# A change to a kernel

A Trainium2 kernel in Tile for eight cores. Each change is traced through the code before it is run; then its result is given, and at the end why.

## The inputs

From the reference program:

~~~python
D_MODEL = 1024
BATCH = 1
SEQ = 1024
DEPTH = 1
HEAD_DIM = 64
ATTN_HEADS = 8
ATTN_KV_HEADS = 2
ATTN_GROUP = ATTN_HEADS // ATTN_KV_HEADS
RET_HEADS = 8
ATTN_WIDTH = ATTN_HEADS * HEAD_DIM
KV_WIDTH = ATTN_KV_HEADS * HEAD_DIM
RET_WIDTH = RET_HEADS * HEAD_DIM
MIX_WIDTH = ATTN_WIDTH + RET_WIDTH
IN_PROJ = ATTN_WIDTH + 2 * KV_WIDTH + 4 * RET_WIDTH
WINDOW = 128
BLOCK = 128
RET_CHUNK = 128
ROPE_THETA = 10000.0
D_FF = -(-8 * D_MODEL // (3 * 256)) * 256
EPS = 1e-6
NEG_INF = -1e30
kernel_name = "hymba_swa_retention_encoder_block"
_drawn_inputs = setup_float32
def setup_float32(seed: int = 0) -> dict:
    key = jax.random.key(0)
    ks = jax.random.split(key, 16)
    f32 = jnp.float32
    nrm = lambda k, shape, fan_in: jax.random.normal(k, shape, f32) * fan_in ** -0.5
    base_decay = np.log(1.0 - 2.0 ** (-5.0 - np.arange(RET_HEADS))).astype(np.float32)
    base_decay = jnp.asarray(base_decay)[None, :]
    return {
        "x": jax.random.normal(ks[0], (BATCH, SEQ, D_MODEL), f32),
        "attn_norm_w": 1.0 + 0.02 * jax.random.normal(ks[1], (DEPTH, D_MODEL), f32),
        "w_in": nrm(ks[2], (DEPTH, D_MODEL, IN_PROJ), D_MODEL),
        "q_norm_w": 1.0 + 0.02 * jax.random.normal(ks[3], (DEPTH, HEAD_DIM), f32),
        "k_norm_w": 1.0 + 0.02 * jax.random.normal(ks[4], (DEPTH, HEAD_DIM), f32),
        "attn_sink": 0.5 * jax.random.normal(ks[5], (DEPTH, ATTN_HEADS), f32),
        "ret_log_decay_fwd": base_decay * (1.0 + 0.05 * jax.random.normal(ks[6], (DEPTH, RET_HEADS), f32)),
        "ret_log_decay_bwd": base_decay * (1.0 + 0.05 * jax.random.normal(ks[7], (DEPTH, RET_HEADS), f32)),
        "ret_norm_w": 1.0 + 0.02 * jax.random.normal(ks[8], (DEPTH, RET_WIDTH), f32),
        "w_out": nrm(ks[9], (DEPTH, MIX_WIDTH, D_MODEL), MIX_WIDTH),
        "ffn_norm_w": 1.0 + 0.02 * jax.random.normal(ks[10], (DEPTH, D_MODEL), f32),
        "w_gate": nrm(ks[11], (DEPTH, D_MODEL, D_FF), D_MODEL),
        "w_up": nrm(ks[12], (DEPTH, D_MODEL, D_FF), D_MODEL),
        "w_down": nrm(ks[13], (DEPTH, D_FF, D_MODEL), D_FF),
    }
def setup_float32(seed=0):
    import zlib
    import numpy as np
    out = dict(_drawn_inputs(seed))
    spreads = {}
    factors = {'attn_norm_w': 2.84,
     'q_norm_w': 8.0,
     'k_norm_w': 8.0,
     'attn_sink': 8.0,
     'ret_norm_w': 6.842,
     'ffn_norm_w': 4.222}
    for name, (base, spread) in spreads.items():
        noise = np.random.default_rng([zlib.crc32(name.encode()), seed]).standard_normal(out[name].shape)
        drawn = base * np.exp(spread * noise) if base else spread * noise
        out[name] = __import__('jax').numpy.asarray(drawn.astype(out[name].dtype))
    for name, factor in factors.items():
        out[name] = (out[name] * factor).astype(out[name].dtype)
    return out
def setup_inputs():
    return {k: jnp.asarray(v).astype(jnp.bfloat16) for k, v in setup_float32(0).items()}
~~~

## The kernel

This version passes the check below. Parts that the changes do not touch are left out, as marked.

~~~python
from contextlib import ExitStack
import numpy as np
import ml_dtypes
from concourse import bass, mybir
from concourse.libnrt import PhysicalAddress, get_dma_mask_from_physical, logical_to_physical_core_id
BF = mybir.dt.bfloat16
F32 = mybir.dt.float32
ALL = [list(range(8))]
ACTF = mybir.ActivationFunctionType
OP = mybir.AluOpType
AX = mybir.AxisListType
EPS = 1e-6
NEG = -1e30
def input_shard_spec():
    return {
        "x": (None, ("core_a", "core_b"), None),
        "w_gate": (None, None, "hbm"),
        "w_up": (None, None, "hbm"),
        "w_down": (None, "hbm", None),
    }
C_E1D, C_E2D, C_EX = 0, 128, 256
C_T = 384
C_ROPE = 420
C_MASK = C_ROPE + 512
C_N = C_MASK + 768
def _tables():
    bt = np.zeros((8, 128, C_N), np.float32)
    ft = np.zeros((8, 128, 2, 2, 64), np.float32)
# ... lines 29 to 54 stand in the diff
            bw = (qq - q - 1) if qq > q else None
            for r in range(128):
                if fwd_rows[r]:
                    if fw is None:
                        T3[r, 4 + k] = NEG
                    else:
                        T1[r, 4 + k] = 256 * fw
                else:
                    if bw is None:
                        T3[r, 4 + k] = NEG
# ... lines 65 to 73 stand in the diff
                ok = (np.abs(kp - qp) <= 128) & (kp >= 0) & (kp < 1024)
                s = C_MASK + tl * 384 + j * 128
                t[:, s:s + 128] = np.where(ok, 0.0, NEG)
            ang = (blk[tl] * 128 + i)[:, None] * inv[None, :]
            cs = np.concatenate([np.cos(ang), np.cos(ang)], -1)
            sn = np.concatenate([-np.sin(ang), np.sin(ang)], -1)
            ft[c, :, tl, 0] = cs; ft[c, :, tl, 1] = sn
            s = C_ROPE + tl * 256
            t[:, s:s + 64] = cs; t[:, s + 64:s + 128] = sn
            t[:, s + 128:s + 192] = cs * 0.125; t[:, s + 192:s + 256] = sn * 0.125
# ... lines 84 to 89 left out
def _send(cc, ph, rank, to, src, dst, sem):
    pa = PhysicalAddress.from_phys(ph[to])
    cc.remote_dma_fused([bass.RemoteDMATransfer(
        dma_engine_mask=_mask(ph, rank, to), srcs=[src],
        dsts=[bass.Dst(dst, rid=pa.rid, pnc=pa.pnc, write_sem=sem.sem)])])
def swap_with_sibling(tc, cc, r, dst, src):
    for arm in tc.SwitchCoreId([mybir.EngineType.Pool], n=256):
        rank, ph = _peers(arm)
        _send(cc, ph, rank, rank ^ 1, src, dst, r)
    cc.wait_inc(r, 16, acquire=[dst])
def gather_to_first(tc, cc, r, dst, src):
    for arm in tc.SwitchCoreId([mybir.EngineType.Pool], n=256):
        rank, ph = _peers(arm)
        _send(cc, ph, rank, 0, src, dst[:, rank, :], r)
        if rank == 0:
            cc.wait_inc(r, sum(bin(_mask(ph, k, 0)).count("1") for k in range(8)), acquire=[dst])
def all_gather(cc, r, dst, src):
    cc.remote_dma_broadcast_einops(dst, src, remote_sem=r, repeat="R p f -> S p R f")
    cc.wait_inc(r, 16, acquire=[dst])
def kernel(tc, ins, outs):
# ... lines 110 to 115 left out
    def after(a, b):
        tc.add_manual_dep(a.ins, b.ins.name, mybir.DependencyInfo(
            mybir.DependencyClass.Sync, mybir.DependencyReason.DATA), reason="load pacing")
    with tc.sbuf_pool(name="sb", bufs=1) as sb, tc.sbuf_pool(name="wk", bufs=2) as wk, \
            tc.psum_pool(name="ps", bufs=1) as ps, ExitStack() as stack:
        def mm(nm="mm"):
            return ps.tile([128, 512], F32, name="mm", tag="mm", bufs=6)
        def tp():
            return ps.tile([128, 1024], BF, name="tp", tag="tp", bufs=2)
        nrow = sb.tile([16, 128], BF, name="nrow")
        idn_t = sb.tile([128, 128], BF, name="idn")
        xx = sb.tile([128, 2, 1024], BF, name="xx")
# ... lines 128 to 135 left out
        qkw = sb.tile([128, 2, 64], BF, name="qkw")
        wq = sb.tile([128, 8, 512], BF, name="wq", tag="wq")
        wrg = sb.tile([128, 8, 256], BF, name="wrg", tag="wrg")
        rnw = sb.tile([128, 4, 64], BF, name="rnw")
        idn = idn_t[:]
        def ld(out, in_):
            nc.sync.dma_start(out=out, in_=in_)
        ld(xx[:, 0, :], x[0, 0:128, :])
        ld(idn_t[:], itab[:, :])
        ld(xx[:, 1, :], x[0, 128:256, :])
        ld(nrow[0:8, :], ins["attn_norm_w"][0].rearrange("(k p) -> k p", p=128))
        pid = nc.partition_id()
        par = pid % 2
        oth = 1 - par
        nc.scalar.dma_start(out=wak[:, :, 0:64], in_=w_in[:, :, bass.ds(512 + par * 64, 64)])
        nc.scalar.dma_start(out=wak[:, :, 64:128], in_=w_in[:, :, bass.ds(640 + par * 64, 64)])
        nc.scalar.preload_act_table_set("exp_and_others")
        tsrc = btab[bass.ds(pid, 1)].rearrange("o p c -> p (o c)")
        for i, k in enumerate((0, 4)):
            ld(wkv[:, k:k + 4, 0:256], w_in[:, k:k + 4, bass.ds(1280 + par * 256, 256)])
# ... lines 156 to 161 stand in the diff
                ld(tb[:, 0:C_MASK], tsrc[:, 0:C_MASK])
# ... lines 163 to 203 stand in the diff
            return wd
        mhalf = sb.tile([128, 16], F32, name="mhalf")
        nc.vector.memset(mhalf[:], -0.5)
        def rsqrt(dst, src, n):
            nc.gpsimd.tensor_tensor(out=dst, in0=src, in1=mhalf[:, 0:n], op=OP.pow)
        ex = sb.tile([128, 388], BF, name="ex")
        exf = sb.tile([128, 256], BF, name="exf")
# ... lines 211 to 219 stand in the diff
        wr = sb.tile([128, 2, 2, 2, 64], F32, name="wr")
        def rope_table(eng, i):
            for t in range(2):
                eng.tensor_tensor(out=wr[:, t, i, 0, :], in0=ff[:, t, 0, :], in1=qkw[:, i, :], op=OP.mult)
                eng.tensor_tensor(out=wr[:, t, i, 1, :].rearrange("p (a b) -> p a b", a=2),
                                  in0=ff[:, t, 1, :].rearrange("p (a b) -> p a b", a=2),
                                  in1=qkw[:, i, :].rearrange("p (a b) -> p a b", a=2)[:, ::-1, :], op=OP.mult)
        def warm(n):
            p_ = mm()
            for i in range(n):
                nc.tensor.matmul(p_[:], lhsT=zero[:, 0:128], rhs=zero[:], start=True, stop=True)
# ... lines 231 to 233 left out
        nw = sb.tile([128, 16], F32, name="nw")
# ... lines 235 to 240 left out
        def x_square(t):
            sq = wk.tile([128, 1024], BF, name="sq", bufs=1)
# ... lines 243 to 276 left out
        def proj(t, w, n):
            p_ = mm()
            for k in range(8):
                nc.tensor.matmul(p_[:, 0:n], lhsT=xT[t][:, k, :], rhs=w[:, k, 0:n], start=k == 0, stop=k == 7)
            return p_
# ... lines 282 to 292 left out
        for k0 in (0, 4):
# ... lines 294 to 299 left out
        ep2 = sb.tile([128, 2], F32, name="ep2")
        nc.vector.tensor_scalar_mul(ep2[:], ms[:], EPS)
        rx = [r2[:, t:t + 1] for t in range(2)]
        epsx = [ep2[:, t:t + 1] for t in range(2)]
# ... lines 304 to 306 left out
        for t in range(2):
            sq = wk.tile([128, 64], F32, name="ksq")
            nc.scalar.activation(sq[:], pak[t][:, 0:64], ACTF.Square, accum_out=kss[:, t:t + 1])
        for t in range(2):
            nc.scalar.activation(ex[:, 256 + 66 * t:320 + 66 * t], pak[t][:, 64:128], ACTF.Copy, scale=rx[t])
        for t in range(2):
            nc.vector.tensor_scalar(out=kms[:, t:t + 1], in0=kss[:, t:t + 1], scalar1=1.0 / 64, scalar2=epsx[t], op0=OP.mult, op1=OP.add)
        fk = sb.tile([128, 2], F32, name="fk")
        rsqrt(fk[:], kms[:], 2)
        for t in range(2):
            t1, t2 = rope(pak[t][:, 0:64].unsqueeze(1), wr[:, t, 1, 0, :], wr[:, t, 1, 1, :], 1, F32, "ak")
            k_ = wk.tile([128, 64], F32, name="ks")
            nc.vector.tensor_tensor(out=k_[:], in0=t1[:, 0, :], in1=t2[:, 0, :], op=OP.add)
            ks.append(k_)
# ... lines 321 to 337 stand in the diff
            t1, t2 = rope(krv[:, 0], tb[:, c:c + 64], tb[:, c + 64:c + 128], 4, BF, "rk")
            k2 = sb.tile([128, 4, 64], BF, name=f"rk{t}")
            nc.vector.tensor_tensor(out=k2[:], in0=t1[:], in1=t2[:], op=OP.add)
            kz = sb.tile([128, 4, 2, 64], BF, name=f"kz{t}")
            for a, eng in ((1, nc.gpsimd), (0, nc.vector)):
                eng.tensor_tensor(out=kz[:, :, a, :], in0=k2[:], in1=g9[:, a, :].unsqueeze(2).to_broadcast([128, 4, 64]), op=OP.mult)
# ... lines 344 to 357 stand in the diff
        nc.vector.tensor_tensor(out=f1[:], in0=kvp[:, 0], in1=bc(3), op=OP.mult)
        nc.vector.tensor_tensor(out=f2[:], in0=kvp[:, 1], in1=bc(4), op=OP.mult)
        nc.vector.tensor_tensor(out=h4(exf[:]), in0=f1[:], in1=f2[:], op=OP.add)
# ... lines 361 to 373 stand in the diff
        qss = sb.tile([128, 2, 4], F32, name="qss")
        qms = sb.tile([128, 2, 4], F32, name="qms")
        st = []
        for t in range(2):
            av = h4(pq[t][:, 0:256])
            qr = wk.tile([128, 4, 64], BF, name="qr")
            for h in range(4):
                sq = wk.tile([128, 64], F32, name="qsq")
                nc.scalar.activation(sq[:], av[:, h], ACTF.Square, accum_out=qss[:, t, h:h + 1])
            nc.scalar.activation(qr[:], h4(pq[t][:, 256:512]), ACTF.Copy, scale=rx[t])
            if t == 0:
                nc.scalar.activation(DT[:], ea[:], ACTF.Exp)
                nc.scalar.activation(kv[:], kvp[:], ACTF.Copy)
# ... lines 387 to 393 stand in the diff
            c = C_ROPE + t * 256
            t1, t2 = rope(qr[:], tb[:, c:c + 64], tb[:, c + 64:c + 128], 4, BF, "rq")
            qd = wk.tile([128, 4, 2, 64], BF, name="qd")
            nc.vector.tensor_tensor(out=qd[:], in0=t1[:].unsqueeze(2).to_broadcast([128, 4, 2, 64]),
                                    in1=t2[:].unsqueeze(2).to_broadcast([128, 4, 2, 64]), op=OP.add)
            st.append((qa, qd))
        pend = []
        def gate(t):
            z = wk.tile([128, 256], BF, name="rgz")
            th = wk.tile([128, 256], BF, name="rgt")
            nc.scalar.activation(th[:], prg[t][:, 0:256], ACTF.Tanh, scale=hr2[:, t:t + 1])
            nc.scalar.activation(z[:], prg[t][:, 0:256], ACTF.Copy, scale=hr2[:, t:t + 1])
            pend.append((z, th))
        def gate_pool(t):
            z, th = pend[t]
            zw = wk.tile([128, 256], BF, name="rgw")
            nc.gpsimd.tensor_tensor(out=zw[:], in0=z[:], in1=rnw[:].rearrange("p a b -> p (a b)"), op=OP.mult)
            s_ = sb.tile([128, 4, 64], BF, name=f"sg{t}")
# ... lines 412 to 415 left out
        def q_transposes(t):
            qa, qd = st[t]
            pt = tp()
            for j in range(2):
                nc.tensor.transpose(pt[:, j * 128:(j + 1) * 128], qa[:, 2 * j:2 * j + 2, :].rearrange("p a d -> p (a d)"), idn)
            big = sb.tile([128, 8, 128], BF, name=f"qkT{t}", tag=f"qkT{t}")
            nc.scalar.activation(big[:, 0:2, :], pt[:, 0:256].rearrange("p (k n) -> p k n", k=2), ACTF.Copy)
            for j in range(2):
                nc.tensor.transpose(pt[:, 256 + j * 128:384 + j * 128], rk[t][:, 2 * j:2 * j + 2, :].rearrange("p a d -> p (a d)"), idn)
            for h in range(4):
                nc.tensor.transpose(pt[:, 512 + h * 128:640 + h * 128], qd[:, h, :, :].rearrange("p a d -> p (a d)"), idn)
            nc.scalar.activation(big[:, 2:8, :], pt[:, 256:1024].rearrange("p (k n) -> p k n", k=6), ACTF.Copy)
            aqT.append(big[:, 0:2, :]); rkT.append(big[:, 2:4, :]); rqT.append(big[:, 4:8, :])
        prg.append(proj(0, wrg, 256))
# ... lines 430 to 449 stand in the diff
            for h in range(4):
                nc.tensor.matmul(s2[h % 2][:, (h // 2) * 128:(h // 2) * 128 + 128], lhsT=rkT[t][rows(h), h // 2, :], rhs=rqT[t][rows(h), h, :], start=True, stop=True)
            sd = sb.tile([128, 4, 128], BF, name=f"sd{t}")
            for a in range(2):
                nc.vector.tensor_tensor(out=sd[:].rearrange("p (j a) n -> p a j n", a=2)[:, a], in0=h4(s2[a][:])[:, 0:2],
                                        in1=DT[:].rearrange("p (j a) n -> p a j n", a=2)[:, a], op=OP.mult)
            return sd
        def qk_local(t):
            s4 = [mm() for h in range(4)]
            for h in range(4):
                nc.tensor.matmul(s4[h][:, 0:256], lhsT=aqT[t][rows(h), h // 2, :], rhs=ex[rows(h), 0:256], start=True, stop=True)
            return s4
        def qk_halo(t, s4):
            for h in range(4):
                nc.tensor.matmul(s4[h][:, 256:384], lhsT=aqT[t][rows(h), h // 2, :], rhs=halo[t][rows(h), 0:128], start=True, stop=True)
        rin = sb.tile([128, 4, 64], F32, name="rin")
        for k in range(1, 4):
            src = agf[:, bass.ds((pid + 2 * k) % 8, 1), :].rearrange("p o (h d) -> p (o h) d", h=4)
            if k == 1:
                nc.gpsimd.tensor_tensor(out=rin[:], in0=src, in1=bc(5), op=OP.mult)
            else:
                tmp = wk.tile([128, 4, 64], F32, name="rtmp", tag="f256", bufs=4)
                nc.gpsimd.tensor_tensor(out=tmp[:], in0=src, in1=bc(4 + k), op=OP.mult)
                nc.gpsimd.tensor_tensor(out=rin[:], in0=rin[:], in1=tmp[:], op=OP.add)
        grin = sb.tile([128, 4, 64], F32, name="grin")
        gin = nc.gpsimd.tensor_tensor(out=grin[:], in0=rin[:], in1=bc(2), op=OP.mult)
        St = [sb.tile([128, 4, 64], BF, name=f"St{t}") for t in range(2)]
# ... lines 477 to 487 stand in the diff
            msk, mraw = st
            cm = C_MASK + t * 384
            for h in hs:
                mk = wk.tile([128, 384], F32, name="mk", tag="mk", bufs=6)
                nc.vector.tensor_tensor_reduce(out=mk[:], in0=s4[h][:, 0:384], in1=tb[:, cm:cm + 384], scale=sc[t][:, h:h + 1], scalar=NEG,
                                               op0=OP.add, op1=OP.max, accum_out=mraw[:, h:h + 1])
                msk.append(mk)
            return st
        def attn_shift(t, mraw):
            nm_ = sb.tile([128, 4], F32, name=f"nm{t}")
            nc.vector.scalar_tensor_tensor(out=nm_[:], in0=mraw[:], scalar=-1.0, in1=nsink[:], op0=OP.mult, op1=OP.min)
            es = sb.tile([128, 4], F32, name=f"es{t}")
            nc.vector.tensor_tensor(out=es[:], in0=nm_[:], in1=nsink[:], op=OP.subtract)
            return nm_, es
        def attn_exp(t, st, dve):
# ... lines 503 to 529 left out
        def attn_out(t, st, y):
            op_, es = st
            ov = op_[:, 0:260].rearrange("p (h d) -> p h d", h=4)
            den = sb.tile([128, 4], F32, name=f"den{t}")
            nc.vector.tensor_tensor(out=den[:], in0=ov[:, :, 64], in1=es[:], op=OP.add)
            rd = sb.tile([128, 4], F32, name=f"rd{t}")
            nc.vector.reciprocal(rd[:], den[:])
            nc.vector.tensor_tensor(out=y[:, 0:4, :], in0=ov[:, :, 0:64], in1=rd[:].unsqueeze(2).to_broadcast([128, 4, 64]), op=OP.mult)
        def ret_mm(t):
            o_ = mm()
            for h in range(4):
                nc.tensor.matmul(o_[:, h * 64:h * 64 + 64], lhsT=sds[t][:, h, :], rhs=rv[t][:, h, :], start=True, stop=False)
                nc.tensor.matmul(o_[:, h * 64:h * 64 + 64], lhsT=qxi[t][:, h, :], rhs=St[t][:, h, :], start=False, stop=True)
            return o_
        def ret_sq(t, o_):
            sq = wk.tile([128, 4, 64], F32, name="osq", tag="f256", bufs=4)
            nc.scalar.activation(sq[:], h4(o_[:, 0:256]), ACTF.Square)
            return sq
        def ret_norm2(items):
            oss = sb.tile([128, 2, 4], F32, name="oss")
            rr = sb.tile([128, 2, 4], F32, name="rr")
            for t, o_, sq in items:
                nc.vector.tensor_reduce(out=oss[:, t], in_=sq[:], axis=AX.X, op=OP.add)
            nc.vector.tensor_scalar(out=oss[:], in0=oss[:], scalar1=1.0 / 64, scalar2=EPS, op0=OP.mult, op1=OP.add)
            nc.gpsimd.tensor_tensor(out=rr[:], in0=oss[:], in1=mhalf[:, 0:8].rearrange("p (a b) -> p a b", a=2), op=OP.pow)
            def rest():
              res = {}
              for t, o_, sq in items:
                og = wk.tile([128, 4, 64], F32, name="og", tag="f256", bufs=4)
                nc.vector.tensor_tensor(out=og[:], in0=h4(o_[:, 0:256]), in1=sg[t][:], op=OP.mult)
                res[t] = (og, rr[:, t])
              return res
            return rest
        def ret_out(t, st, y):
            og, rr = st
            nc.vector.tensor_tensor(out=y[:, 4:8, :], in0=og[:], in1=rr.unsqueeze(2).to_broadcast([128, 4, 64]), op=OP.mult)
        ys = [sb.tile([128, 8, 64], BF, name=f"y{t}") for t in range(2)]
        yTs = [sb.tile([128, 4, 128], BF, name=f"yT{t}") for t in range(2)]
        def y_tr(t, part, eng):
            pt = tp()
            for c in range(2):
                nc.tensor.transpose(pt[:, c * 128:(c + 1) * 128], ys[t][:, 4 * part + 2 * c:4 * part + 2 * c + 2, :].rearrange("p a d -> p (a d)"), idn)
            pv = pt[:, 0:256].rearrange("p (c n) -> p c n", c=2)
            dst = yTs[t][:, 2 * part:2 * part + 2, :]
            if eng:
# ... lines 575 to 655 stand in the diff
        for i, (a, b) in enumerate(PIECES):
            if i % 2 == 0:
                gp = sb.tile([128, 2, 8, 256], BF, name=f"gat{i}", tag=f"wo{i // 2}")
            gats.append(gp[:, i % 2])
            drs.append(sb.tile([128, b - a], BF, name=f"drecv{i}"))
            dss.append(sb.tile([128, b - a], BF, name=f"dsib{i}"))
        for g in gats:
# ... lines 663 to 715 stand in the diff
        sib_part(1)
        own_part(0)
        sib_part(2)
        own_part(1)
        sib_part(3)
        own_part(2)
        own_part(3)
        stack.pop_all().close()
~~~

## The check

Each version is built for the chip and then run in the instruction-level simulator with its race detector on. The run must end, and the outputs must be finite and agree with the reference within bounds. A version can fail by a data race, a semaphore race, a deadlock, NaN or inf, wrong values, a read of memory that it has not written, or a refusal by the build. The simulator fills memory that was never written with NaN and refuses most reads of bytes that still belong to an earlier tile. Tile gives a tile its slot at its first write; tiles of one tag take their slots in the order in which the code first writes them, while other ready work may be reordered; a deadlock over slots is found when the kernel is built.

## Change 1, to the kernel above

~~~diff
--- before.py
+++ after.py
@@ -29,26 +29,22 @@
     i = np.arange(128)
     inv = 10000.0 ** (-np.arange(0, 64, 2) / 64.0)
     for c in range(8):
-        q, p = c // 2, c % 2
-        blk = [c, c ^ 1, None]
+        q = c // 2
+        blk = [2 * q, 2 * q + 1]
         m, n = i[:, None], i[None, :]
         t = bt[c]
         t[:, C_E1D:C_E1D + 128] = np.maximum(n - m, 0)
         t[:, C_E2D:C_E2D + 128] = np.maximum(m - n, 0)
-        fwd_rows = (i < 64) == (p == 0)
+        fwd_rows = i < 64
         t[:, C_EX:C_EX + 128] = np.where(fwd_rows[:, None], n + 1, 128 - n)
         t[:, C_T + 27] = fwd_rows
         t[:, C_T + 28] = ~fwd_rows
         T1 = np.zeros((128, 9)); T2 = np.zeros((128, 9)); T3 = np.zeros((128, 9))
-        for a in range(2):
-            if (a == 0) == (p == 0):
-                T1[:, a] = 127 - i
-            else:
-                T2[:, a] = i
-        isA = i < 64
+        T1[:, 0] = 127 - i
+        T2[:, 1] = i
         T1[:, 2] = np.where(fwd_rows, 128, 0); T2[:, 2] = np.where(fwd_rows, 0, 128)
-        T1[:, 3] = np.where(isA & fwd_rows, 128, 0); T2[:, 3] = np.where(isA & ~fwd_rows, 128, 0)
-        T1[:, 4] = np.where(~isA & fwd_rows, 128, 0); T2[:, 4] = np.where(~isA & ~fwd_rows, 128, 0)
+        T1[:, 3] = np.where(fwd_rows, 128, 0)
+        T2[:, 4] = np.where(fwd_rows, 0, 128)
         for k in range(1, 4):
             qq = (q + k) % 4
             fw = (q - 1 - qq) if qq < q else None
@@ -65,9 +61,9 @@
                     else:
                         T2[r, 4 + k] = 256 * bw
         t[:, C_T:C_T + 9] = T1; t[:, C_T + 9:C_T + 18] = T2; t[:, C_T + 18:C_T + 27] = T3
-        halo = [c - 1 if p == 0 else c + 1, c + 2 if p == 0 else c - 2]
+        halo = [2 * q - 1, 2 * q + 2]
         for tl in range(2):
-            kb = [c, c ^ 1, halo[tl]]
+            kb = [2 * q, 2 * q + 1, halo[tl]]
             for j, b in enumerate(kb):
                 kp = b * 128 + n
                 qp = blk[tl] * 128 + m
@@ -156,6 +152,7 @@
             ld(wkv[:, k:k + 4, 256:512], w_in[:, k:k + 4, bass.ds(1792 + par * 256, 256)])
             if i == 0:
                 ld(ff[:].rearrange("p a b c -> p (a b c)"), ftab[bass.ds(pid, 1)].rearrange("o p c -> p (o c)"))
+                ld(qkw[:, 0, :], ins["q_norm_w"][0:1, :].to_broadcast([128, 64]))
                 ld(qkw[:, 1, :], ins["k_norm_w"][0:1, :].to_broadcast([128, 64]))
                 ld(dec[:, 0, :], ins["ret_log_decay_fwd"][0:1, bass.ds(par * 4, 4)].to_broadcast([128, 4]))
                 ld(dec[:, 1, :], ins["ret_log_decay_bwd"][0:1, bass.ds(par * 4, 4)].to_broadcast([128, 4]))
@@ -163,41 +160,42 @@
         for k in (0, 4):
             ld(wq[:, k:k + 4, 0:256], w_in[:, k:k + 4, bass.ds(par * 256, 256)])
             ld(wq[:, k:k + 4, 256:512], w_in[:, k:k + 4, bass.ds(768 + par * 256, 256)])
-        ld(qkw[:, 0, :], ins["q_norm_w"][0:1, :].to_broadcast([128, 64]))
         ld(wrg[:], w_in[:, :, bass.ds(2304 + par * 256, 256)])
         ld(tb[:, C_MASK:C_N], tsrc[:, C_MASK:C_N])
         ld(dec[:, 2, :], ins["attn_sink"][0:1, bass.ds(par * 4, 4)].to_broadcast([128, 4]))
         ld(rnw[:].rearrange("p a b -> p (a b)"), ins["ret_norm_w"][0:1, bass.ds(par * 256, 256)].to_broadcast([128, 256]))
         ld(nrow[8:16, :], ins["ffn_norm_w"][0].rearrange("(k p) -> k p", p=128))
-        xsel = [xx[:, bass.ds(par, 1), :], xx[:, bass.ds(oth, 1), :]]
-        xsel = [a.rearrange("p o f -> p (o f)") for a in xsel]
+        xsel = [xx[:, 0, :], xx[:, 1, :]]
         w_out = ins["w_out"][0]
         wo = [sb.tile([128, 4, 1024], BF, name=f"wo{i}", tag=f"wo{i}") for i in range(2)]
         wg = sb.tile([128, 8, 1408], BF, name="wg")
         wu = sb.tile([128, 8, 1408], BF, name="wu")
+        paced = []
+        def pace(a, dep):
+            after(a, dep)
+            if len(paced) >= 2:
+                after(a, paced[-2])
+            paced.append(a)
         def load_wo(dep):
-            last = None
             for i, pr in enumerate((par, oth)):
                 for hf in range(2):
-                    last = nc.sync.dma_start(out=wo[i][:, 2 * hf:2 * hf + 2, :],
-                                             in_=w_out[bass.ds(512 * hf + pr * 256, 256), :].rearrange("(c p) f -> p c f", p=128))
-                    after(last, dep)
-            return last
+                    pace(nc.sync.dma_start(out=wo[i][:, 2 * hf:2 * hf + 2, :],
+                                           in_=w_out[bass.ds(512 * hf + pr * 256, 256), :].rearrange("(c p) f -> p c f", p=128)), dep)
         GU = [(0, 3), (3, 6), (6, 9), (9, 11)]
         def load_gu(i, dep):
             a, b = GU[i]
-            for w, nm in ((wg, "w_gate"), (wu, "w_up")):
-                for k in (0, 4):
-                    last = nc.sync.dma_start(out=w[:, k:k + 4, a * 128:b * 128],
-                                             in_=ins[nm][0].rearrange("(k p) c -> p k c", p=128)[:, k:k + 4, a * 128:b * 128])
-                    after(last, dep)
-            return last
+            for k in (0, 4):
+                for w, nm in ((wg, "w_gate"), (wu, "w_up")):
+                    pace(nc.sync.dma_start(out=w[:, k:k + 4, a * 128:b * 128],
+                                           in_=ins[nm][0].rearrange("(k p) c -> p k c", p=128)[:, k:k + 4, a * 128:b * 128]), dep)
         def load_wd(dep):
             wd = [None] * 11
             j = 0
             for tag, n in (("wkv", 4), ("wak", 1), ("wq", 4), ("wrg", 2)):
                 w = sb.tile([128, n, 1024], BF, name="wd" + tag, tag=tag)
-                after(nc.sync.dma_start(out=w[:], in_=ins["w_down"][0, j * 128:(j + n) * 128, :].rearrange("(k p) c -> p k c", p=128)), dep)
+                for a in range(0, n, 2):
+                    b = min(n, a + 2)
+                    pace(nc.sync.dma_start(out=w[:, a:b, :], in_=ins["w_down"][0, (j + a) * 128:(j + b) * 128, :].rearrange("(k p) c -> p k c", p=128)), dep)
                 for i in range(n):
                     wd[j + i] = w[:, i, :]
                 j += n
@@ -211,9 +209,9 @@
         agk = sb.tile([128, 8, 388], BF, name="agk", tag="agk")
         agf = sb.tile([128, 8, 256], BF, name="agf")
         nc.gpsimd.memset(ex[:, 256:388], 1.0)
-        yTr = sb.tile([128, 4, 128], BF, name="yTr")
+        yTr = [sb.tile([128, 4, 128], BF, name=f"yTr{t}") for t in range(2)]
         mT = sb.tile([128, 2, 8, 128], BF, name="mT")
-        cc = stack.enter_context(tc.collective(replica_groups=ALL, sems=4, shared_outs=[agk[:], agf[:], yTr[:], mT[:, 1]]))
+        cc = stack.enter_context(tc.collective(replica_groups=ALL, sems=4, shared_outs=[agk[:], agf[:], yTr[0][:], yTr[1][:]]))
         stack.enter_context(tc.manual_schedule(engines={mybir.EngineType.PE, mybir.EngineType.DVE, mybir.EngineType.Activation, mybir.EngineType.Pool}))
         bc = lambda i: g9[:, i, :].unsqueeze(2).to_broadcast([128, 4, 64])
         h4 = lambda a: a.rearrange("p (h d) -> p h d", h=4)
@@ -321,17 +319,14 @@
         nc.scalar.activation(g9[:], e9[:], ACTF.Exp)
         for h in range(4):
             ea_ops(h)
-        kps = tp()
+        kds = []
         for t in range(2):
             kd = wk.tile([128, 2, 64], BF, name="kd")
             nc.vector.tensor_scalar(out=kd[:], in0=ks[t][:].unsqueeze(1).to_broadcast([128, 2, 64]), scalar1=fk[:, t:t + 1], scalar2=None, op0=OP.mult)
-            nc.tensor.transpose(kps[:, t * 128:(t + 1) * 128], kd[:].rearrange("p a d -> p (a d)"), idn)
-        nc.vector.tensor_copy(ex[:, 0:256], kps[:, 0:256])
-        all_gather(cc, cc.sems[0], agk[:], ex[:])
-        rope_table(nc.gpsimd, 0)
+            kds.append(kd)
         rk, rv, kzs = [], [], []
         pq = []
-        for t in range(2):
+        def ret_keys(t):
             krv = sb.tile([128, 2, 4, 64], BF, name=f"krv{t}")
             nc.scalar.activation(krv[:], pkv[t][:].rearrange("p (a h d) -> p a h d", a=2, h=4), ACTF.Copy, scale=rx[t])
             c = C_ROPE + t * 256 + 128
@@ -344,14 +339,22 @@
             for h in (2 * t, 2 * t + 1):
                 nc.scalar.activation(XI[:, h, :], tb[:, C_EX:C_EX + 128], ACTF.Exp, scale=lr[:, 0, h:h + 1])
             rk.append(k2); rv.append(krv[:, 1]); kzs.append(kz)
+        ret_keys(0)
         pq.append(proj(0, wq, 512))
+        kps = tp()
+        for t in range(2):
+            nc.tensor.transpose(kps[:, t * 128:(t + 1) * 128], kds[t][:].rearrange("p a d -> p (a d)"), idn)
+        nc.vector.tensor_copy(ex[:, 0:256], kps[:, 0:256])
+        rope_table(nc.gpsimd, 0)
+        all_gather(cc, cc.sems[0], agk[:], ex[:])
+        ret_keys(1)
+        pq.append(proj(1, wq, 512))
         kvp = ps.tile([128, 2, 4, 64], F32, name="kvp", tag="mm", bufs=6)
         def kv_state(t):
             for h in range(4):
                 nc.tensor.matmul(kvp[:, t, h, :], lhsT=kzs[t][:, h, :, :].rearrange("p a d -> p (a d)"), rhs=rv[t][:, h, :], start=True, stop=True)
         kv_state(0)
         kv_state(1)
-        pq.append(proj(1, wq, 512))
         f1 = sb.tile([128, 4, 64], F32, name="f1")
         f2 = sb.tile([128, 4, 64], F32, name="f2")
         kv = sb.tile([128, 2, 4, 64], F32, name="kv")
@@ -361,13 +364,17 @@
         all_gather(cc, cc.sems[3], agf[:], exf[:])
         prg = []
         halo = [None, None]
-        slots = [(pid + 14 - par * 4) % 8, (pid + 2 + par * 4) % 8]
-        for t in (1, 0):
+        slots = [(pid + 6) % 8, (pid + 2) % 8]
+        for t in range(2):
             o = 1 - t
             hk = sb.tile([128, 194], BF, name=f"halo{t}")
             hc = nc.gpsimd.tensor_copy(hk[:, 0:128], agk[:, bass.ds(slots[t], 1), o * 128:(o + 1) * 128].rearrange("p o c -> p (o c)"))
             nc.gpsimd.tensor_copy(hk[:, 128:194], agk[:, bass.ds(slots[t], 1), 256 + o * 66:322 + o * 66].rearrange("p o c -> p (o c)"))
             halo[t] = hk
+        load_wo(hc)
+        load_gu(0, hc)
+        ep64 = sb.tile([128, 2], F32, name="ep64")
+        nc.vector.tensor_scalar_mul(ep64[:], ep2[:], 64.0)
         hr2 = sb.tile([128, 2], F32, name="hr2")
         nc.vector.tensor_scalar_mul(hr2[:], r2[:], 0.5)
         aqT, rqT, rkT, qxi, sc, sg = [], [], [], [None, None], [], []
@@ -387,7 +394,7 @@
             t1, t2 = rope(av, wr[:, t, 0, 0, :], wr[:, t, 0, 1, :], 4, F32, "aq")
             qa = wk.tile([128, 4, 64], BF, name="qa")
             nc.vector.tensor_tensor(out=qa[:], in0=t1[:], in1=t2[:], op=OP.add)
-            nc.vector.tensor_scalar(out=qms[:, t], in0=qss[:, t], scalar1=1.0 / 64, scalar2=epsx[t], op0=OP.mult, op1=OP.add)
+            nc.vector.tensor_scalar(out=qms[:, t], in0=qss[:, t], scalar1=1.0, scalar2=ep64[:, t:t + 1], op0=OP.mult, op1=OP.add)
             fq = sb.tile([128, 4], F32, name=f"fq{t}")
             rsqrt(fq[:], qms[:, t], 4)
             sc.append(fq)
@@ -430,20 +437,13 @@
         q_transposes(0)
         prg.append(proj(1, wrg, 256))
         gate(0)
+        gate(1)
         q_transposes(1)
-        gate(1)
-        nrp = tp()
-        nc.tensor.transpose(nrp[:, 0:16], nrow[:], idn[0:16, 0:16])
-        nc.vector.tensor_copy(nw[:, 8:16], nrp[:, 8:16])
         nc.vector.tensor_scalar_mul(nsink[:], dec[:, 2, :], -1.0)
         def mk_qxi(t):
             qx = sb.tile([128, 4, 128], BF, name=f"qxi{t}")
             nc.vector.tensor_tensor(out=qx[:], in0=rqT[t], in1=XI[:], op=OP.mult)
             qxi[t] = qx
-        def mk_sc(t):
-            s_ = sb.tile([128, 4], F32, name=f"sc{t}")
-            nc.vector.tensor_scalar_mul(s_[:], sc[t][:], 0.125)
-            sc[t] = s_
         rows = lambda h: slice((h % 2) * 64, (h % 2) * 64 + 64)
         def ret_scores(t):
             s2 = [mm(), mm()]
@@ -477,11 +477,6 @@
         A, B = slice(0, 64), slice(64, 128)
         gate_pool(0)
         gate_pool(1)
-        load_wo(gin)
-        load_gu(0, gin)
-        mk_sc(0)
-        mk_sc(1)
-        s4a = qk_local(1)
         def attn_max(t, s4, hs, st=None):
             if st is None:
                 st = ([], sb.tile([128, 4], F32, name=f"mraw{t}"))
@@ -575,81 +570,143 @@
                 nc.scalar.activation(dst, pv, ACTF.Copy)
             else:
                 nc.vector.tensor_copy(dst, pv)
-        qk_halo(1, s4a)
+        hb = sb.tile([128, 2, 1024], BF, name="hb")
+        hs = sb.tile([128, 2, 4], F32, name="hs")
+        hm = sb.tile([128, 2], F32, name="hm")
+        hr = sb.tile([128, 2], F32, name="hrs")
+        actT = sb.tile([128, 11, 2, 128], BF, name="actT")
+        def ret_norm(t, o_, sq):
+            oss = sb.tile([128, 4], F32, name=f"oss{t}")
+            rr = sb.tile([128, 4], F32, name=f"rr{t}")
+            nc.vector.tensor_reduce(out=oss[:], in_=sq[:], axis=AX.X, op=OP.add)
+            nc.vector.tensor_scalar(out=oss[:], in0=oss[:], scalar1=1.0 / 64, scalar2=EPS, op0=OP.mult, op1=OP.add)
+            rsqrt(rr[:], oss[:], 4)
+            return rr
+        def ret_gate(t, o_):
+            og = wk.tile([128, 4, 64], F32, name="og", tag="f256", bufs=4)
+            nc.vector.tensor_tensor(out=og[:], in0=h4(o_[:, 0:256]), in1=sg[t][:], op=OP.mult)
+            return og
+        def state_in(t):
+            R, O = (A, B) if t == 0 else (B, A)
+            nc.scalar.activation(St[t][R], rin[R], ACTF.Copy)
+            nc.vector.tensor_tensor(out=St[t][O], in0=grin[O], in1=kv[O, 1 - t], op=OP.add)
+        def out_proj(t, hp, recv):
+            for f in range(2):
+                for c in range(4):
+                    src, wi = (yTr[t], 1) if recv else (yTs[t], 0)
+                    nc.tensor.matmul(hp[f][:], lhsT=src[:, c, :], rhs=wo[wi][:, c, f * 512:(f + 1) * 512],
+                                     start=not recv and c == 0, stop=recv and c == 3)
+        def h_sum(t, hp):
+            for i, (a, b) in enumerate(((0, 256), (256, 512), (512, 768), (768, 1024))):
+                nc.vector.tensor_tensor(out=hb[:, t, a:b], in0=hp[a // 512][:, a % 512:a % 512 + b - a], in1=xsel[t][:, a:b], op=OP.add)
+                sq = wk.tile([128, 1024], BF, name="sq", bufs=1)
+                nc.scalar.activation(sq[:, a:b], hb[:, t, a:b], ACTF.Square, accum_out=hs[:, t, i:i + 1])
+            nc.vector.tensor_reduce(out=hm[:, t:t + 1], in_=hs[:, t], axis=AX.X, op=OP.add)
+            nc.vector.tensor_scalar(out=hm[:, t:t + 1], in0=hm[:, t:t + 1], scalar1=1.0 / 1024, scalar2=EPS, op0=OP.mult, op1=OP.add)
+            rsqrt(hr[:, t:t + 1], hm[:, t:t + 1], 1)
+            dg = sb.tile([128, 128], BF, name=f"dg{t}")
+            nc.vector.tensor_scalar(out=dg[:], in0=idn, scalar1=hr[:, t:t + 1], scalar2=None, op0=OP.mult)
+            return dg
+        def h_transpose(t, dg):
+            for ks_, eng in (((5, 6, 7), 1), ((0, 1, 2), 0), ((3, 4), 0)):
+                pm = mm()
+                n, k0 = len(ks_), ks_[0]
+                for i, k in enumerate(ks_):
+                    nc.tensor.matmul(pm[:, i * 128:(i + 1) * 128], lhsT=hb[:, t, k * 128:(k + 1) * 128], rhs=dg[:], start=True, stop=True)
+                if eng:
+                    for i, k in enumerate(ks_):
+                        nc.scalar.activation(mT[:, t, k, :], pm[:, i * 128:(i + 1) * 128], ACTF.Copy, scale=nw[:, 8 + k:9 + k])
+                else:
+                    nc.vector.tensor_tensor(out=mT[:, t, k0:k0 + n, :], in0=pm[:, 0:n * 128].rearrange("p (k n) -> p k n", k=n),
+                                            in1=nw[:, 8 + k0:8 + k0 + n].unsqueeze(2).to_broadcast([128, n, 128]), op=OP.mult)
+        def ffn_mm(t, js):
+            p_ = mm()
+            for i, j in enumerate(js):
+                for g, w in enumerate((wg, wu)):
+                    for k in range(8):
+                        last = nc.tensor.matmul(p_[:, (2 * g + i) * 128:(2 * g + i) * 128 + 128], lhsT=w[:, k, j * 128:(j + 1) * 128],
+                                                rhs=mT[:, t, k, :], start=k == 0, stop=k == 7)
+            return p_, js, last
+        def ffn_act(t, st):
+            p_, js, _ = st
+            n = len(js) * 128
+            th = wk.tile([128, 256], F32, name="th")
+            nc.scalar.activation(th[:, 0:n], p_[:, 0:n], ACTF.Tanh, scale=0.5)
+            ga = wk.tile([128, 256], F32, name="ga")
+            nc.vector.scalar_tensor_tensor(out=ga[:, 0:n], in0=th[:, 0:n], scalar=1.0, in1=p_[:, 0:n], op0=OP.add, op1=OP.mult)
+            nc.vector.scalar_tensor_tensor(out=actT[:, js[0]:js[0] + len(js), t, :], in0=ga[:, 0:n].rearrange("p (j n) -> p j n", n=128), scalar=0.5,
+                                           in1=p_[:, 256:256 + n].rearrange("p (j n) -> p j n", n=128), op0=OP.mult, op1=OP.mult)
+        JS = [(0, 1), (2, 3), (4, 5), (6, 7), (8, 9), (10,)]
         sds = [None, None]
+        s4a = qk_local(0)
+        qk_halo(0, s4a)
+        a0 = attn_max(0, s4a, range(4))
+        sh0 = attn_shift(0, a0[1])
         sds[0] = ret_scores(0)
         mk_qxi(0)
-        a1 = attn_max(1, s4a, range(4))
+        at0 = attn_exp(0, (a0[0],) + sh0, (0, 1, 0, 1))
+        state_in(0)
+        s4b = qk_local(1)
+        qk_halo(1, s4b)
+        o0 = ret_mm(0)
+        sq0 = ret_sq(0, o0)
+        a1 = attn_max(1, s4b, range(2))
+        rr0 = ret_norm(0, o0, sq0)
+        at0()
+        og0 = ret_gate(0, o0)
+        attn_out(0, at0.res, ys[0])
+        y_tr(0, 0, 1)
+        ret_out(0, (og0, rr0), ys[0])
+        y_tr(0, 1, 0)
+        swap_with_sibling(tc, cc, cc.sems[1], yTr[0][:], yTs[0][:])
+        hp0 = [mm(), mm()]
+        out_proj(0, hp0, False)
+        attn_max(1, s4b, range(2, 4), a1)
         sh1 = attn_shift(1, a1[1])
+        at1 = attn_exp(1, (a1[0],) + sh1, (0, 1, 0, 1))
         sds[1] = ret_scores(1)
-        s4b = qk_local(0)
-        qk_halo(0, s4b)
-        at1 = attn_exp(1, (a1[0],) + sh1, (0, 1, 0, 1))
-        nc.scalar.activation(St[1][B], rin[B], ACTF.Copy)
-        nc.scalar.activation(St[0][A], rin[A], ACTF.Copy)
         mk_qxi(1)
-        nc.vector.tensor_tensor(out=St[1][A], in0=grin[A], in1=kv[A, 0], op=OP.add)
-        nc.vector.tensor_tensor(out=St[0][B], in0=grin[B], in1=kv[B, 1], op=OP.add)
-        a0 = attn_max(0, s4b, range(2))
+        out_proj(0, hp0, True)
+        state_in(1)
+        dg0 = h_sum(0, hp0)
         o1 = ret_mm(1)
-        o0 = ret_mm(0)
         sq1 = ret_sq(1, o1)
-        sq0 = ret_sq(0, o0)
-        rn = ret_norm2([(1, o1, sq1), (0, o0, sq0)])
-        attn_max(0, s4b, range(2, 4), a0)
-        sh0 = attn_shift(0, a0[1])
+        rr1 = ret_norm(1, o1, sq1)
+        nrp = tp()
+        nc.tensor.transpose(nrp[:, 0:16], nrow[:], idn[0:16, 0:16])
+        nc.vector.tensor_copy(nw[:, 8:16], nrp[:, 8:16])
+        h_transpose(0, dg0)
         at1()
-        at0 = attn_exp(0, (a0[0],) + sh0, (1, 0, 1, 0))
-        rn = rn()
+        fa = ffn_mm(0, JS[0])
+        load_gu(1, fa[2])
+        load_gu(2, fa[2])
+        load_gu(3, fa[2])
+        wd = load_wd(fa[2])
+        og1 = ret_gate(1, o1)
         attn_out(1, at1.res, ys[1])
+        ret_out(1, (og1, rr1), ys[1])
+        ffn_act(0, fa)
         y_tr(1, 0, 1)
-        ret_out(1, rn[1], ys[1])
         y_tr(1, 1, 0)
-        swap_with_sibling(tc, cc, cc.sems[1], yTr[:], yTs[1][:])
-        at0()
-        ret_out(0, rn[0], ys[0])
-        y_tr(0, 1, 0)
-        attn_out(0, at0.res, ys[0])
-        hp = [mm(), mm()]
-        order = [(yTr, 1, c) for c in range(4)] + [(yTs[0], 0, c) for c in (2, 3, 0, 1)]
-        for part in (order[:4], order[4:]):
-            for f in range(2):
-                for i, (src, wi, c) in enumerate(part):
-                    last = nc.tensor.matmul(hp[f][:], lhsT=src[:, c, :], rhs=wo[wi][:, c, f * 512:(f + 1) * 512],
-                                            start=wi == 1 and i == 0, stop=wi == 0 and i == 3)
-                    if wi == 1 and f == 0 and i == 0:
-                        load_gu(1, last)
-            if part[0][1] == 1:
-                y_tr(0, 0, 1)
-        h_ = sb.tile([128, 1024], F32, name="h")
-        hb = sb.tile([128, 1024], BF, name="hb", tag="qkT1")
-        hs = sb.tile([128, 4], F32, name="hs")
-        for i, (a, b) in enumerate(((0, 256), (256, 512), (512, 768), (768, 1024))):
-            nc.vector.tensor_tensor(out=hb[:, a:b], in0=hp[a // 512][:, a % 512:a % 512 + b - a], in1=xsel[0][:, a:b], op=OP.add)
-            sq = wk.tile([128, 1024], BF, name="sq", bufs=1)
-            nc.scalar.activation(sq[:, a:b], hb[:, a:b], ACTF.Square, accum_out=hs[:, i:i + 1])
-        hm = sb.tile([128, 1], F32, name="hm")
-        nc.vector.tensor_reduce(out=hm[:], in_=hs[:], axis=AX.X, op=OP.add)
-        nc.vector.tensor_scalar(out=hm[:], in0=hm[:], scalar1=1.0 / 1024, scalar2=EPS, op0=OP.mult, op1=OP.add)
-        hr = sb.tile([128, 1], F32, name="hrs")
-        rsqrt(hr[:], hm[:], 1)
-        dg = sb.tile([128, 128], BF, name="dg")
-        nc.vector.tensor_scalar(out=dg[:], in0=idn, scalar1=hr[:], scalar2=None, op0=OP.mult)
-        for ks_, eng in (((5, 6, 7), 1), ((0, 1, 2), 0), ((3, 4), 0)):
-            pm = mm()
-            n, k0 = len(ks_), ks_[0]
-            for i, k in enumerate(ks_):
-                nc.tensor.matmul(pm[:, i * 128:(i + 1) * 128], lhsT=hb[:, k * 128:(k + 1) * 128], rhs=dg[:], start=True, stop=True)
-            if eng:
-                for i, k in enumerate(ks_):
-                    nc.scalar.activation(mT[:, 0, k, :], pm[:, i * 128:(i + 1) * 128], ACTF.Copy, scale=nw[:, 8 + k:9 + k])
-            else:
-                nc.vector.tensor_tensor(out=mT[:, 0, k0:k0 + n, :], in0=pm[:, 0:n * 128].rearrange("p (k n) -> p k n", k=n),
-                                        in1=nw[:, 8 + k0:8 + k0 + n].unsqueeze(2).to_broadcast([128, n, 128]), op=OP.mult)
-        swap_with_sibling(tc, cc, cc.sems[2], mT[:, 1], mT[:, 0])
-        for f in range(2):
-            sl = slice(f * 512, (f + 1) * 512)
-            nc.vector.tensor_tensor(out=h_[:, sl], in0=hp[f][:], in1=xsel[0][:, sl], op=OP.add)
+        swap_with_sibling(tc, cc, cc.sems[2], yTr[1][:], yTs[1][:])
+        fa = ffn_mm(0, JS[1])
+        ffn_act(0, fa)
+        hp1 = [mm(), mm()]
+        out_proj(1, hp1, False)
+        fa = ffn_mm(0, JS[2])
+        ffn_act(0, fa)
+        out_proj(1, hp1, True)
+        fa = ffn_mm(0, JS[3])
+        dg1 = h_sum(1, hp1)
+        ffn_act(0, fa)
+        fa = ffn_mm(0, JS[4])
+        ffn_act(0, fa)
+        h_transpose(1, dg1)
+        fa = ffn_mm(0, JS[5])
+        ffn_act(0, fa)
+        for js in JS:
+            fa = ffn_mm(1, js)
+            ffn_act(1, fa)
         stack.pop_all().close()
         PIECES = [(0, 256), (256, 512), (512, 768), (768, 1024)]
         gats, drs, dss = [], [], []
@@ -663,53 +720,26 @@
             nc.gpsimd.memset(g, 0.0)
         cc = stack.enter_context(tc.collective(replica_groups=ALL, sems=8, shared_outs=gats + [g[:] for g in drs]))
         stack.enter_context(tc.manual_schedule(engines={mybir.EngineType.PE, mybir.EngineType.DVE, mybir.EngineType.Activation, mybir.EngineType.Pool}))
-        actT = sb.tile([128, 11, 256], BF, name="actT", tag="agk")
-        def gu(p_, j, t):
-            cs = slice(0, 256) if t is None else slice(t * 128, t * 128 + 128)
-            last = None
-            for i, w in enumerate((wg, wu)):
-                for k in range(8):
-                    last = nc.tensor.matmul(p_[:, i * 256 + cs.start:i * 256 + cs.stop], lhsT=w[:, k, j * 128:(j + 1) * 128],
-                                            rhs=mT[:, :, k, :] if t is None else mT[:, t, k, :], start=k == 0, stop=k == 7)
-            return last
-        first = [mm() for j in range(3)]
-        for j in range(3):
-            gu(first[j], j, 0)
-        for j in range(11):
-            if j < 3:
-                p_ = first[j]
-                last = gu(p_, j, 1)
-            else:
-                p_ = mm()
-                gu(p_, j, None)
-            if j == 0:
-                load_gu(2, last)
-                load_gu(3, last)
-                wd = load_wd(last)
-            th = wk.tile([128, 256], F32, name="th")
-            nc.scalar.activation(th[:], p_[:, 0:256], ACTF.Tanh, scale=0.5)
-            ga = wk.tile([128, 256], F32, name="ga")
-            nc.vector.scalar_tensor_tensor(out=ga[:], in0=th[:], scalar=1.0, in1=p_[:, 0:256], op0=OP.add, op1=OP.mult)
-            nc.vector.scalar_tensor_tensor(out=actT[:, j, :], in0=ga[:], scalar=0.5, in1=p_[:, 256:512], op0=OP.mult, op1=OP.mult)
         fo = out[0].rearrange("(r p) f -> p r f", p=128)
         def down(i, t):
             a, b = PIECES[i]
             p_ = mm()
             for j in range(11):
-                nc.tensor.matmul(p_[:, 0:b - a], lhsT=actT[:, j, t * 128:t * 128 + 128], rhs=wd[j][:, a:b], start=j == 0, stop=j == 10)
+                nc.tensor.matmul(p_[:, 0:b - a], lhsT=actT[:, j, bass.ds(t, 1), :].rearrange("p o n -> p (o n)"), rhs=wd[j][:, a:b], start=j == 0, stop=j == 10)
             return p_
         def sib_part(i):
             a, b = PIECES[i]
-            p_ = down(i, 1)
+            p_ = down(i, oth)
             nc.scalar.activation(dss[i][:], p_[:, 0:b - a], ACTF.Copy)
             swap_with_sibling(tc, cc, cc.sems[i], drs[i][:], dss[i][:])
         def own_part(i):
             a, b = PIECES[i]
             sl = slice(a, b)
-            p_ = down(i, 0)
-            nc.vector.tensor_tensor(out=h_[:, sl], in0=h_[:, sl], in1=drs[i][:], op=OP.add)
+            p_ = down(i, par)
+            hd = wk.tile([128, 256], F32, name="th")
+            nc.vector.tensor_tensor(out=hd[:], in0=hb[:, bass.ds(par, 1), sl].rearrange("p o f -> p (o f)"), in1=drs[i][:], op=OP.add)
             fin = sb.tile([128, b - a], BF, name=f"fin{i}")
-            done = nc.vector.tensor_tensor(out=fin[:], in0=p_[:, 0:b - a], in1=h_[:, sl], op=OP.add)
+            done = nc.vector.tensor_tensor(out=fin[:], in0=p_[:, 0:b - a], in1=hd[:], op=OP.add)
             gather_to_first(tc, cc, cc.sems[4 + i], gats[i], fin[:])
             after(nc.sync.dma_start(out=fo[:, :, sl], in_=gats[i]), done)
         sib_part(0)
~~~

### Trace

1. Hunks in order.
- Tables: `blk`, `fwd_rows`, T1/T2 columns 0 to 4, `halo` and `kb` become the pair's natural order.
- Loads: the `qkw[:, 0, :]` load moves earlier; `xsel` is static; `pace` adds edges on the sync queue for `wo`, `wg`, `wu` and `wd` (tags wkv, wak, wq, wrg).
- Collective: `yTr` becomes two tiles, and `mT[:, 1]` leaves `shared_outs`; sems stay 4.
- Key path: `kds`, `ret_keys(t)`, `kps` later, `pq[1]` before `kvp`.
- Halo slots: `(pid + 6) % 8` and `(pid + 2) % 8`; `ep64` replaces `mk_sc`.
- Order: `gate(1)` before `q_transposes(1)`; `nrp` later.
- Main body: each core makes h for both tiles; the FFN moves into phase one, with new `hb`, `actT` and `dg`.
- Tail: `down` indexes `actT` by `oth`/`par`; the residual is `hb[par]`.

2. Tables. Take c=3: q=1, blocks 2 and 3. `kz[:, :, 0, :]` lands in kvp rows 0 to 63 with exponent 127-i on the forward decay, and `a=1` lands in rows 64 to 127 with i on the backward decay. In `f1` and `f2`, block 0 gets `bc(3)` = forward 128 on rows 0 to 63, and block 1 gets `bc(4)` = backward 128 on rows 64 to 127. A forward pair state is block 0 decayed by 128 plus block 1, so it is right. In `state_in`, St[0] takes rin on A and grin+kv[B,1] on B; St[1] takes rin on B and grin+kv[A,0] on A. Each row half gets its direction's neighbour, on odd cores too. The printed code has no remaining use of `p` as parity or of `isA`; lines 84 to 89 are left out.

3. Halos. Tile 0 needs block 2q-1: the previous pair, same parity, is core pid-2 = pid+6, second tile, and `o = 1 - t` = 1. Tile 1 needs 2q+2: core pid+2, first tile, o=0. For pid=3: cores 1 and 5, blocks 1 and 4; the mask uses 1 and 4. At the ends, pid=0 reads core 6, and `kp >= 0` masks it. `ex[:, 0:256]` holds blocks 2q and 2q+1, the first two entries of `kb`. Closed.

4. Does x agree? `ld(xx[:, 0, :], x[0, 0:128, :])` and the `xx[:, 1, :]` load take the pair's two blocks. The old selection called `xx[:, par]` own, so index 0 is the even block, and static `xsel` matches `blk`.

5. Scale of q. `qms = qss + 64*eps*ms`, so the -0.5 power is one eighth of `(qss/64 + eps*ms)^-0.5`; the 0.125 of `mk_sc` is carried. `ep64` is written on VectorE from `ep2` before the loop. `sc` is read directly in `attn_max`.

6. Pool order around the first gather: `kz` of tile 0, `rope_table`, the gather with its wait, `kz` of tile 1, the second gather. The first gather's source `ex` comes from `kps`, `pak` and the memset, none behind that wait. kvp needs `kzs[1]`, behind the wait, but no core needs kvp to send `ex`. No cycle. `rope_table(nc.gpsimd, 0)` reads `qkw[:, 0, :]`, whose load is now with the first loads.

7. mm slots (6 banks). At `pq[1]`, pkv0 and pkv1 have been read on ScalarE by `ret_keys`, and at most pak, pkv and pq tiles are live: two of each, six. pak readers are already issued before kvp. Later: s4a takes 4, and `ret_scores(0)` takes 2, making 6. s4b needs s4a released, and `attn_max(0, s4a, range(4))` precedes on VectorE. Then o0 is a fifth live tile, after s2 is read by the multiply. `attn_max(1, s4b, range(2))` frees two; s4b[2], s4b[3], o0 and the PV output (inside the omitted `attn_exp`) make four. hp0 adds two, for six at most, and `ret_gate(0, o0)` and `attn_out(0)` precede anyway. Then `attn_max(1, s4b, range(2, 4), a1)` frees the rest; ret_scores(1) makes 4 with hp0; o1 comes next. `h_sum(0, hp0)` frees hp0 before three pm tiles join o1. Each later fa is read promptly; hp1 plus fa tiles and then three pm tiles stay inside six. Every reader that frees a bank stands earlier on its own queue than anything waiting on that bank.

8. Other tags. mk has bufs=6: four for tile 0, two for tile 1, then two more after `attn_exp(0)` has been issued. f256 has 4: rtmp twice, sq0, og0, sq1, og1, with the first ones released by then. kd has two tiles and two buffers. tp has two: `nrp` falls between `attn_exp(1)` and `at1()`; the omitted lines decide whether `attn_exp` holds tp tiles open there, but `nrp` is read at once by the next VectorE copy.

9. Swaps. `cc.sems[1]` carries yTr[0] and `cc.sems[2]` carries yTr[1], each once with wait 16; sems 0 and 3 serve the gathers. Could two increments meet one wait? Within this collective no semaphore has two uses. Both siblings send yTs[0] before needing yTr[0], and the send waits on nothing behind the Pool wait. `rsqrt(hr...)` and `rr1` follow the wait on Pool, and the send needs neither.

10. Output projection. `start=not recv and c == 0` opens each bank, and `stop=recv and c == 3` ends it; f=0 and f=1 use separate banks, so the Trainium skill's rule that a first matmul clears the whole bank's bits does no harm. Sibling rows of w_out are `wo[1]`, matched to yTr[t], the same tile t on both cores now that order is natural. `attn_out` and `ret_out` both precede their part's `y_tr`.

11. FFN. JS[0]: columns 0 to 255 gate, 256 to 511 up. JS[5]=(10,): gate 0 to 127, up 256 to 383; `ffn_act` with n=128 reads exactly those. Groups in one bank run one after another, so a later clearing of bits does not touch unfinished sums. Each VectorE op has one PSUM input. `mT[:, t]` is fully written: k 5 to 7, 0 to 2, 3 to 4. `nw[:, 8:16]` is written before `h_transpose(0, dg0)`.

12. Pacing. JS[1] needs columns of GU[1], loaded after `fa[2]` of JS[0]; JS[0] needs only GU[0], which depends on `hc`. The `paced[-2]` edges point backwards only. wd overwrites wkv, wak, wq and wrg, last read by projections already issued; the tile release orders it. No cycle.

13. Tail. `down(i, oth)` computes the sibling's tile from this core's d_ff half, and `own_part` adds `hb[par]`, `drs` and own p_. Rank c receives block 2q+par = c, matching `fo`. All of `actT[:, j, t, :]` is written for both t. A register-offset `lhsT` keeps partitions in dim 0. hb in bf16 instead of fp32 rounds the residual by about 2^-9; small against a bf16 output.

14. Space. Growth: actT 128*11*2*2 = 5632 (it left tag agk, still 6208), hb 4096 against h_ 4096 removed, yTr 1024, dg 256, small tiles: about 7 KiB. Printed large tiles come to roughly 190 to 205 KB of about 208 KiB, with tb's type and the `attn_exp` tiles omitted. The total cannot be formed; this remains an open risk.

15. Weighing. Table, halo, state and sibling orders agree, and semaphores and banks close. The riskiest new access is `actT[:, j, bass.ds(t, 1), :]` in the tail, whose bytes are written by `ffn_act` for both tiles. What remains open is SBUF space and the unseen parts of `attn_exp`. The forecast is a pass.

Verdict before the run: it passes the check (chance of passing: 77 in 100).

### Result

The version passed the check.

## Why change 1 passed

A near version read memory that it had not written, or went out of bounds:

~~~text
concourse.bass_interp.WorkerFailure: Worker process crashed during simulation: 1 (exit code 1), 2 (exit code 1), 3 (exit code 1), 4 (exit code 1), 5 (exit code 1), 6 (exit code 1), 7 (exit code 1), 8 (exit code 1)
Worker 1 raised RuntimeError: Attempt to read data for sbuf tensor wr_169 (id: 31) accessed memory that's uninitialized
(The other workers' errors are in this exception's `raised`, and on stderr.)
~~~

From that version to this one:

~~~diff
--- before.py
+++ after.py
@@ -327,5 +327,5 @@
         rk, rv, kzs = [], [], []
         pq = []
-        for t in range(2):
+        def ret_keys(t):
             krv = sb.tile([128, 2, 4, 64], BF, name=f"krv{t}")
             nc.scalar.activation(krv[:], pkv[t][:].rearrange("p (a h d) -> p a h d", a=2, h=4), ACTF.Copy, scale=rx[t])
@@ -340,8 +340,13 @@
                 nc.scalar.activation(XI[:, h, :], tb[:, C_EX:C_EX + 128], ACTF.Exp, scale=lr[:, 0, h:h + 1])
             rk.append(k2); rv.append(krv[:, 1]); kzs.append(kz)
+        ret_keys(0)
         pq.append(proj(0, wq, 512))
         kps = tp()
         for t in range(2):
             nc.tensor.transpose(kps[:, t * 128:(t + 1) * 128], kds[t][:].rearrange("p a d -> p (a d)"), idn)
+        nc.vector.tensor_copy(ex[:, 0:256], kps[:, 0:256])
+        rope_table(nc.gpsimd, 0)
+        all_gather(cc, cc.sems[0], agk[:], ex[:])
+        ret_keys(1)
         pq.append(proj(1, wq, 512))
         kvp = ps.tile([128, 2, 4, 64], F32, name="kvp", tag="mm", bufs=6)
~~~

The easiest place to break was the moved key path. Three writes that stood in the old loop or just before it must still stand before their readers: `ex[:, 0:256]`, the query slice of `wr`, and tile 1's `rk`, `rv` and `kzs`. In this version `nc.vector.tensor_copy(ex[:, 0:256], kps[:, 0:256])` precedes the gather that sends `ex`. `rope_table(nc.gpsimd, 0)` precedes the query loop, whose `rope(av, wr[:, t, 0, 0, :], wr[:, t, 0, 1, :], ...)` reads `wr[:, t, 0]`. `ret_keys(1)` precedes `kv_state(1)`. The key table `wr[:, t, 1]` is a different slice, so it does not cover that read.

The near version has none of these lines after the `kps` transposes: no copy, no `rope_table(nc.gpsimd, 0)`, no gather. All eight workers crashed; the printed one names `wr_169` as uninitialized. The only write to `wr` that the repair adds is `rope_table(nc.gpsimd, 0)`, and the only printed reader of the slice it fills is the query rope.

The table's own input is also ready: `ld(qkw[:, 0, :], ...)` is issued with the first loads. In the near version `ex`'s key columns and `agk` would also have gone unwritten, but the printed worker stopped at `wr`.

On a chip. No chip run of this version is shown, and a pass in the simulator leaves that open.

The trace in hindsight. The forecast was right. Step 6 decided it: it places `rope_table`, the `ex` copy and the gather, though it closes them as ordering and never names the read of `wr[:, t, 0]`.

Step 6 is false in "kvp needs `kzs[1]`, behind the wait": `cc.wait_inc` as called executes nothing; this core's later reads and writes of `agk` wait, and making `kzs[1]` does not touch `agk`. Step 9 is false in "`rsqrt(hr...)` and `rr1` follow the wait on Pool" for the same reason: Pool holds no such wait, and what orders `rsqrt(hr...)` behind the swap is the read of `yTr[0]` in `out_proj(0, hp0, True)`. Its conclusion that the send needs neither stands.



The pass settles step 14's space doubt and the omitted `attn_exp` parts in steps 7 and 8, which rested on left-out lines.

To carry over. When a setup loop is split into a function and interleaved with other work, check that every statement that stood around the loop, such as a table build, a PSUM copy or a gather, still stands before the first reader of the exact slice it writes.
